# A change to a kernel

A Trainium2 kernel in raw Bass. Each change is traced through the code before it is run; then its result is given, and at the end why.

## The inputs

From the reference program:

~~~python
D_MODEL = 1024
BATCH = 1
SEQ = 512
DEPTH = 1
CHUNK = 64
QBLK = 128
N_MIXERS = 4
N_MEM = 256
ATT_HEADS = 16
ATT_HD = D_MODEL // ATT_HEADS
ML_HEADS = 4
ML_DK = D_MODEL // 2 // ML_HEADS
ML_DV = D_MODEL // ML_HEADS
GLA_HEADS = 4
GLA_DK = D_MODEL // 2 // GLA_HEADS
GLA_DV = D_MODEL // GLA_HEADS
GLA_RANK = 16
GLA_TAU = 16.0
XA_HEADS = 4
XA_HD = D_MODEL // XA_HEADS
D_FF = 2816
CONV_W = 3
DN_ALPHA = (2.0 * DEPTH) ** 0.25
DN_BETA = (8.0 * DEPTH) ** -0.25
LN_EPS = 1e-5
RMS_EPS = 1e-6
FOX_F_BIAS = 2.0
ML_F_BIAS = 3.0
SB_IN = 3 * D_MODEL
FOX_IN = 3 * D_MODEL + ATT_HEADS
ML_WIDTHS = [ML_HEADS * ML_DK, ML_HEADS * ML_DK, ML_HEADS * ML_DV, ML_HEADS * ML_DV, ML_HEADS, ML_HEADS]
GLA_WIDTHS = [GLA_HEADS * GLA_DK, GLA_HEADS * GLA_DK, GLA_HEADS * GLA_DV, GLA_HEADS * GLA_DV, GLA_RANK]
F32 = jnp.float32
HEAD_A = 64
N_HEADS_A = 8
C_A = N_HEADS_A * HEAD_A
R_DECAY = 64
R_ICLR = 64
R_VRES = 32
GN_EPS = HEAD_A * 1e-5
C_B = 512
C_C = 512
N_POOL_GROUPS = 4
def setup_inputs(seed=0):
    out = dict(first_inputs(seed))
    for name, value in second_inputs(seed + 1).items():
        if name != "x":
            out[name + "_2"] = value
    return out
def setup_inputs(seed=0):
    import zlib
    import numpy as np
    out = dict(_drawn_inputs(seed))
    spreads = {}
    factors = {'ffn_conv_b': 4.148,
     'rwkv_w_up_2': 28.766,
     'rwkv_a0_2': 4.333,
     'rwkv_k_k_2': 13.595,
     'rwkv_gn_b_2': 7.606,
     'rwkv_k_a_2': 2.693}
    for name, (base, spread) in spreads.items():
        noise = np.random.default_rng([zlib.crc32(name.encode()), seed]).standard_normal(out[name].shape)
        drawn = base * np.exp(spread * noise) if base else spread * noise
        out[name] = __import__('jax').numpy.asarray(drawn.astype(out[name].dtype))
    for name, factor in factors.items():
        out[name] = (out[name] * factor).astype(out[name].dtype)
    return out
~~~

## The kernel

This version passes the check below. Parts that the changes do not touch are left out, as marked.

~~~python
import numpy as np
from contextlib import ExitStack
import concourse.bass as bass
from concourse import mybir
F32 = mybir.dt.float32
F32R = mybir.dt.float32r
ALU = mybir.AluOpType
ACT = mybir.ActivationFunctionType
P = 128
SEQ = 512
MEM = 256
D = 1024
# ... lines 13 to 15 left out
XA_HEADS = 4
D_FF = 2816
FFB = D_FF // P
NS = SEQ // P
CA = 4
# ... lines 21 to 38 left out
DOWN_UNITS = 3
# ... lines 40 to 49 left out
V_UNITS = [4, 6, 10, 12, 15, 17, 20, 22]
K_UNITS = [7, 25, 27, 30, 32, 35, U0["mem"], U0["mem"] + 1]
V_PAIRS = 4
X_PIECES = [(0, 2), (2, 4), (4, 6), (6, 8)]
VEC_WIDTHS = [("ln_g", 24), ("ln_b", 24), ("ffn_conv", 3 * 2 * FFB), ("ffn_conv_b", 2 * FFB), ("pre", 8), ("post", 8),
              ("mu", 17), ("w0", 4), ("a0", 4), ("k_k", 4), ("k_a", 4), ("r_k", 4), ("gn_w", 4), ("gn_b", 4),
# ... lines 56 to 63 left out
HB = 64
CONST_WIDTHS = [("ident", P), ("mean", P), ("heads", P), ("suffix", P), ("all", P), ("never", P), ("strict", P),
# ... lines 66 to 80 left out
def build_block(nc, w, xT, memT, vec, const, small, pool_count, outT):
    ctx = ExitStack()
    with ctx:
# ... lines 84 to 161 left out
        extra_lo = [at(f"extra_lo{j}", [P, UNIT], kb, F32R) for j, kb in enumerate(EXTRA_AT)]
        extra_stage = [at(f"extra_stage{j}", [P, UNIT], kb) for j, kb in enumerate(EXTRA_AT)]
        extra_hi = [at(f"extra_hi{j}", [P, UNIT], kb + 4, F32R) for j, kb in enumerate(EXTRA_AT)]
        levels = at("levels", [P, len(LEVELS) + 1, HB], 26)
        scan_keep = at("scan_keep", [P, SEQ], 29.5)
        rw_a = at("rw_a", [P, CA, SEQ], A0)
# ... lines 168 to 173 left out
        w_small = at("w_small", [P, 2, SEQ], A0 + 56)
        rw_e = at("rw_e", [P, CA, SEQ], A0 + 60)
        rw_t = at("rw_t", [P, CA, SEQ], A0 + 68)
        lora = at("lora", [P, SEQ], A0 + 84)
        rw_ld = at("rw_ld", [P, CA, SEQ], 80)
        rw_n = at("rw_n", [P, CA, SEQ], 88)
        omm = at("omm", [P, 17], A0 + 88.5)
        rw_b = at("rw_b", [P, CA, SEQ], A0 + 90)
        cen = at("cen", [P, CA, NS], A0 + 88.75)
        oka = at("oka", [P, CA], A0 + 89.5)
        tiny = at("tiny", [P, 1], A0 + 89.75)
        rw_f = at("rw_f", [P, CA, SEQ], 101.5)
# ... lines 186 to 216 left out
        t_hi = [at(f"t_hi{n}", [P, QB, HS], hi, F32R) for n, (hi, lo) in enumerate(T_AT)]
        t_lo = [at(f"t_lo{n}", [P, QB, HS], lo, F32R) for n, (hi, lo) in enumerate(T_AT)]
        t_val = [at(f"t_val{n}", [P, QB, HS], lo) for n, (hi, lo) in enumerate(T_AT)]
        S_AT = (A0 + 88, 24, 28, A0 + 92)
        s_hi = [at(f"s_hi{n}", [P, UNIT // 2], kb, F32R) for n, kb in enumerate(S_AT)]
        s_lo = [at(f"s_lo{n}", [P, UNIT // 2], kb + 2, F32R) for n, kb in enumerate(S_AT)]
        s_val = [at(f"s_val{n}", [P, UNIT // 2], kb + 2) for n, kb in enumerate(S_AT)]
        gates = at("gates", [P, 4, SEQ], A0 + 80)
        bt = at("bt", [P, 4, SEQ], 105.5)
        outs = at("outs", [P, 2, KB, SEQ // 2], 48)
        ps = ctx.enter_context(nc.psum_tensor("ps", [P, 8, 512], F32))
# ... lines 228 to 233 stand in the diff
            return ps[:, 2 + 3 * h:5 + 3 * h, :].rearrange("p b n -> p (b n)")
        def C(name, n=P):
            return con[:, C0[name]:C0[name] + n]
        def V(name, j=0):
            return vcol[:, bass.ds(V0[name] + j, 1)]
        ident = C("ident")
# ... lines 240 to 251 left out
        XO_MEAN, XO_VAR = [6, 4], [7, 5]
# ... lines 253 to 258 left out
        HALF = [slice(0, SEQ // 2), slice(SEQ // 2, SEQ)]
        def xo_cols(n):
            half = XO_PARTS[n][1]
            return slice(0, SEQ) if half is None else HALF[half]
# ... lines 263 to 300 left out
        BEFORE = {s: {n: sum(list(c.values())[:k]) for k, n in enumerate(c)} for s, c in EACH.items()}
        NORMS = {"wo": 0, "xo": 1, "down": 2}
# ... lines 303 to 347 left out
        rw_f_s = sem("rw_f")
        rw_kk_s = sem("rw_kk")
        rw_shifted_s = sem("rw_shifted")
        rw_tanh_s = sem("rw_tanh")
        rw_lora_mm_s = sem("rw_lora_mm")
        rw_sig_s = sem("rw_sig")
        rw_ss_mm_s = sem("rw_ss_mm")
        rw_sqrt_s = sem("rw_sqrt")
        rw_lc_s = sem("rw_lc")
        rw_e_s = sem("rw_e")
        rw_barg_s = sem("rw_barg")
        rw_bmm_s = sem("rw_bmm")
        rw_bonus_s = sem("rw_bonus")
        rw_bcopy_s = sem("rw_bcopy")
# ... lines 362 to 432 left out
        def _(sp):
            sp.dma_start(stage[:, 0, :], w[0]).then_inc(landed[0], 16)
            for a, (k0, k1) in enumerate(X_PIECES):
# ... lines 436 to 494 left out
        def _(pe):
            pe.sem_inc(unit_done, CREDIT)
            def product(out, u, slot, hi, lo, ready=None, blocks=8, k0=0, last_k=None, done=True, between=None):
                pe.wait_ge(wlo_made, 2 * u + 1)
                for k in range(blocks):
                    if k == 4:
                        pe.wait_ge(wlo_made, 2 * u + 2)
                    if between is not None and k in between:
                        between[k]()
                    if ready is not None:
                        pe.wait_ge(*ready(k))
                    if slot is None:
                        wh, wl = unit_hi(u)[:, k * P:(k + 1) * P], unit_lo(u)[:, k * P:(k + 1) * P]
                    else:
                        wh, wl = w_hi[:, slot, k * P:(k + 1) * P], w_lo[:, slot, k * P:(k + 1) * P]
                    first = k0 + k == 0
                    end = k0 + k == (blocks - 1 if last_k is None else last_k)
                    pe.matmul(out, wl, hi(k), start=first, stop=False)
                    pe.matmul(out, wh, lo(k), start=False, stop=False)
                    mm = pe.matmul(out, wh, hi(k), start=False, stop=end)
                if done:
                    mm.then_inc(unit_done, 1)
# ... lines 517 to 542 left out
            def x_rows(k):
                return x_hi[:, k, :]
            def x_rows_lo(k):
# ... lines 546 to 642 left out
            def pair(g):
# ... lines 644 to 648 left out
                product(ps[:, 1, :], u + 1, (u + 1) % RING, x_rows, x_rows_lo)
# ... lines 650 to 664 left out
                product(ps[:, 0, :], u + 3, (u + 3) % RING, x_rows, x_rows_lo,
                        between={5: lambda: later_sums(g, 1), 7: turns})
# ... lines 667 to 680 left out
            product(ps[:, 0, :], U0["wo"] - 1, (U0["wo"] - 1) % RING, x_rows, x_rows_lo)
            def wo_sums():
                for n, (made, key, src) in enumerate(((acc_made, "acc_made", "acc"), (acc2_made, "acc2_made", "acc2"))):
                    pe.wait_ge(made, KB + BEFORE[key]["wo"])
                    pe.matmul(ps[:, 2 + n, :], C("mean"), norm_tile("wo", src)[:], start=True, stop=True).then_inc(sums_done, 1)
# ... lines 686 to 695 left out
            def last_halves(hi, lo):
# ... lines 697 to 711 left out
                for half in range(2):
                    if half:
                        pe.wait_ge(evac, KB + 1 + (EV0["out"] + CREDIT))
                    for n, k in enumerate(PE_TILES):
                        pe.matmul(ps[:, ADD_BANK[half][n], HALF[0]], ident, H[:, k, HALF[half]], start=True, stop=False)
                    for n, k in enumerate(PE_TILES):
                        pe.wait_ge(fin0_s, KB // 2 * half + k // 2 + 1)
                        pe.matmul(ps[:, ADD_BANK[half][n], HALF[0]], ident, Y[:, k, HALF[half]], start=False, stop=True).then_inc(sums_done, 1)
            def half_sums(half):
                o = ps[:, SUM_BANK[half], HALF[0]]
                pe.wait_ge(acc2_made, KB + BEFORE["acc2_made"]["out"])
                pe.matmul(o, C("mean"), acc2[:, HALF[half]], start=True, stop=False)
                pe.wait_ge(sq_made, KB + half + BEFORE["sq_made"]["out"])
                pe.matmul(o, C("mean"), sqv[:, (KB - 1) % 2, HALF[half]], start=False, stop=True).then_inc(sums_done, 1)
            def tile(n, t, hi, lo, between=None):
# ... lines 727 to 731 left out
                product(ps[:, 6 if t == 2 and n != "out" else (u + (n == "wo")) % 2, :], u, u % RING, hi, lo, between=between)
# ... lines 733 to 741 left out
            mem_product(U0["mem"], 4, between={4: wo_sums})
            mem_product(U0["mem"] + 1, 5)
            def xa_scores(h):
# ... lines 745 to 748 left out
                for n, (q, k) in enumerate(((xq_hi, mk_hi), (xq_hi, mk_lo), (xq_lo, mk_hi))):
# ... lines 750 to 765 left out
            def xa_values(h):
# ... lines 767 to 770 left out
                for d in range(2):
                    cols = slice((2 * h + d) * P, (2 * h + d + 1) * P)
                    for n, (v, p) in enumerate(((mv_lo, pT_hi), (mv_hi, pT_hi), (mv_hi, pT_lo))):
# ... lines 774 to 780 left out
            for h in range(XA_HEADS):
                if h == 0:
                    two_products(U0["xq"], x_rows, x_rows_lo, lambda k: (xhi_made, k + 1 + BEFORE["xhi_made"]["wo"]),
                             lambda k: (x_ready, k + 1 + BEFORE["x_ready"]["wo"]))
                for d in range(2 if h else 0):
                    u = U0["xq"] + 2 * h + d
                    pe.wait_ge(evac, EV0["xq"] + 2 * h + d + CREDIT - 1)
                    product(ps[:, u % 2, :], u, u % RING, x_rows, x_rows_lo)
# ... lines 789 to 793 left out
            def xo_sums(half, parts=range(2)):
                for n in parts:
                    made, src, bank = ((acc_made, acc, XO_MEAN[half]), (acc2_made, acc2, XO_VAR[half]))[n]
                    pe.wait_ge(made, BEFORE["acc_made" if n == 0 else "acc2_made"]["xo"] + 8 + 2 * half)
                    pe.matmul(ps[:, bank, HALF[half]], C("mean"), src[:, HALF[half]], start=True, stop=True).then_inc(sums_done, 1)
            def xo_half(t, half, between):
                u, o = U0["xo"] + t, ps[:, XO_BANK[half][t], HALF[half]]
                for k in range(KB):
                    if not half and k % 4 == 0:
                        pe.wait_ge(wlo_made, 2 * u + 1 + k // 4)
                    if k in between:
                        between[k]()
# ... lines 806 to 821 left out
            def halves(u0, banks, key, half, order, ahead):
# ... lines 823 to 832 left out
                for at_n, (n, k) in enumerate(order):
# ... lines 834 to 859 left out
            for l in range(UP_HALVES, UP_BANKS):
                product(ps[:, l, :], U0["up"] + l, (U0["up"] + l) % RING, x_rows, x_rows_lo)
            def up_product(t, i=0):
                pe.wait_ge(ff_conv, UP_TURN * i + (t + 1))
                product(ps[:, t % UP_BANKS, :], UP_TURN * i + (U0["up"] + t), (U0["up"] + t) % RING, x_rows, x_rows_lo)
# ... lines 865 to 869 left out
            def down_tile(t, u, bank, first=False, between=None):
                for c in range(DOWN_UNITS):
                    product(ps[:, bank, :], u + c, (u + c) % RING,
# ... lines 873 to 875 left out
                            between=between if c == DOWN_UNITS - 1 else None)
# ... lines 877 to 884 left out
            def joint_sums():
                for n, (at_n, src) in enumerate(((MU, acc), (VAR, acc2), (GB, acc5), (GY, acc4), (ROOT2, acc3))):
                    pe.wait_ge(acc_made, acc_done(KB - 1, (0, 2, 1, 3, 4)[n]))
                    pe.matmul(joint_place(0, at_n), C("mean"), src[:, HALF[0]], start=True, stop=True).then_inc(sums_done, 1)
            def joint_early():
                for at_n, src in ((MU, acc), (VAR, acc2), (GB, acc5), (GY, acc4), (ROOT2, acc3)):
                    pe.matmul(joint_place(1, at_n), C("mean"), src[:, HALF[1]], start=at_n in (MU, GB, GY), stop=False,
                              skip_group_check=True)
            def joint_late(src, table):
                for at_n, m in table:
                    pe.matmul(joint_place(1, at_n), m, src, start=False, stop=True, skip_group_check=True).then_inc(sums_done, 1)
            def joint_y_sums():
                pe.wait_ge(y_made, BEFORE["y_made"]["down"] + CREDIT + KB + 1)
                joint_late(Y[:, KB - 1, HALF[1]], ((MU, C("mean")), (GB, mean_g[:, 2, :]), (GY, mean_g[:, 1, :])))
            def joint_square_sums():
                pe.wait_ge(sq_made, BEFORE["sq_made"]["down"] + KB + 1)
                joint_late(sqv[:, (KB - 1) % 2, HALF[1]], ((VAR, C("mean")), (ROOT2, mean_g[:, 0, :])))
# ... lines 902 to 915 left out
                    if half:
                        mm.then_inc(unit_done, 1)
                if not half:
                    mm.then_inc(half_tile_s, 1)
            pe.wait_ge(acc_made, BEFORE["acc_made"]["down"] + 1)
            pe.matmul(ps[:, 2, 0:3 * KB], C("mean"), gcol[:, 0:3, :].rearrange("p a n -> p (a n)"), start=True, stop=True).then_inc(sums_done, 1)
# ... lines 922 to 934 stand in the diff
            pe.wait_ge(y_made, BEFORE["y_made"]["down"] + CREDIT + KB)
            joint_early()
            halves(U0["rwkv"], SHIFT_BANK, "pre", 0, FIRST, {FIRST.index((0, 1)): joint_y_sums,
                                 FIRST.index((1, 0)): joint_square_sums,
                                 FIRST.index((2, 0)): lambda: pe.wait_ge(centred, BEFORE["centred"]["down"] + KB),
                                 FIRST.index((3, 0)): lambda: pe.wait_ge(normed, BEFORE["normed"]["down"] + KB),
                                 FIRST.index((4, 0)): lambda: pe.wait_ge(x_scaled, KB)})
# ... lines 942 to 964 stand in the diff
                return tile[rows, j, c * CH:(c + 1) * CH]
            def half(d):
                return slice(HB * d, HB * d + HB)
            def chunk_scores(c, q, bank, n):
                for h in heads_of(q):
                    rows = half(h % 2)
                    o = ps[:, bank + h % 4, :].rearrange("p (a n m) -> p a n m", a=2, n=2)[:, :, n, :]
                    mm = pe.matmul(o, chunk((rw_a, rw_k)[n], h // 2, c, rows),
                                   rw_rkk[rows, h // 2::2 * CA, c * CH:(c + 1) * CH],
# ... lines 974 to 996 left out
            def turn(c):
# ... lines 998 to 1000 left out
                for n, tile in enumerate((rw_a, rw_k, rw_v)):
# ... lines 1002 to 1118 left out
            def level(c, l):
# ... lines 1120 to 1135 left out
                for g in range(2):
# ... lines 1137 to 1143 left out
                    for h in range(4):
                        cols = slice((4 + h) * HB, (5 + h) * HB)
# ... lines 1146 to 1150 left out
            pe.wait_ge(rw_barg_s, CA + 1)
            pe.wait_ge(rw_bcopy_s, 1)
# ... lines 1153 to 1155 left out
            shifted(14, 1)
# ... lines 1157 to 1160 left out
            shifted(15, 1)
            for g in range(2):
                turned_x(0, g)
            shifted(16, 1)
# ... lines 1165 to 1198 left out
            def head_sums(hi, lo):
                for j in range(CA):
                    pe.matmul(ps[:, 4 + j, :], heads_r[:], lo[:, j, :], start=True, stop=False)
                    mm = pe.matmul(ps[:, 4 + j, :], heads_r[:], hi[:, j, :], start=False, stop=True)
                mm.then_inc(gn_mm_s, 1)
# ... lines 1204 to 1206 left out
            head_sums(y_hi, y_lo)
# ... lines 1208 to 1210 left out
            head_sums(sq_hi, sq_lo)
# ... lines 1212 to 1214 left out
            def mix(j):
# ... lines 1216 to 1218 left out
                pe.matmul(ps[:, 2 + j % 2, :], w_small[:, 1, j * P:(j + 1) * P], pld[:, j % 2, :],
                          start=True, stop=True).then_inc(pl_mm_s, 1)
            pe.wait_ge(gn_v_s, 1)
            for j in range(CA):
                for c in range(2):
                    b = U0["pool"] + 2 * j + c
                    pe.wait_ge(evac, EV0["pool"] + 2 * j + c + CREDIT - 1)
                    product(ps[:, b % 2, :], b, b % RING, x_rows, x_rows_lo)
                if j:
                    mix(j - 1)
            def seventh(out, wh, wl, hi, lo, start=False):
                for k in range(QB):
                    cols = slice(k * P, (k + 1) * P)
# ... lines 1232 to 1306 left out
        def _(act):
# ... lines 1308 to 1318 left out
            def take(dst, bank, n, width=SEQ, scale=1.0):
                act.wait_ge(unit_done, n)
                act.activation(dst, ps[:, bank, 0:width], ACT.Copy, scale=scale).then_inc(evac, 1)
# ... lines 1322 to 1328 left out
            act.activation(suffix[:], C("suffix"), ACT.Copy).then_inc(mask_made, 1)
            act.activation(every[:], C("all"), ACT.Copy).then_inc(mask_made, 1)
            act.activation(ident_r[:], ident, ACT.Copy).then_inc(mask_made, 1)
            act.activation(never[:, 0, :], C("never"), ACT.Copy).then_inc(mask_made, 1)
            act.activation(never[:, 1, :], C("never"), ACT.Copy).then_inc(mask_made, 1)
            split_hi(2)
            take(q_sb[:], 1, CREDIT + 1, scale=float(HD_A) ** -0.5)
# ... lines 1336 to 1338 left out
            def take_mem(u, bank, at=MEM):
                act.wait_ge(unit_done, u + CREDIT + 1)
                dst = mem_k[:, K_UNITS.index(u), :] if u in K_UNITS else mem_vT[:, V_UNITS.index(u) % 2, :]
                act.activation(dst, ps[:, bank, at:at + MEM], ACT.Copy).then_inc(evac, 1)
            def pair(g):
                u, last = PAIR_UNIT[g], g == PAIRS - 1
                for h in range(2):
# ... lines 1346 to 1354 left out
                    act.activation(soft[h][:], soft[h][:], ACT.Exp, scale=-1.0).then_inc(sb_ln, 1)
                    act.wait_ge(sb_ln, 3 * (2 * g + h) + 2)
                    act.activation(soft[h][:], soft[h][:], ACT.Ln, bias=1.0).then_inc(sb_ln, 1)
# ... lines 1358 to 1364 left out
                if not last:
                    act.wait_ge(unit_done, u + CREDIT + 2)
                    act.activation(q_hi[:], ps[:, 1, :], ACT.Copy, scale=float(HD_A) ** -0.5)
                    take(q_sb[:], 1, u + CREDIT + 2, scale=float(HD_A) ** -0.5)
# ... lines 1369 to 1406 left out
            def statistics(n, both=True):
# ... lines 1408 to 1411 left out
                act.activation(norm_tile(n, "rstd")[:], norm_tile(n, "rstd")[:], ACT.Ln).then_inc(ln_made, 1)
                act.wait_ge(ln_made, 1 + BEFORE["ln_made"][n])
                act.activation(ps[:, 3, :], norm_tile(n, "rstd")[:], ACT.Exp, scale=-0.5).then_inc(rstd_made, 1)
                if both:
                    split_hi(U0["xq"] + 1 if n == "wo" else U0[n] + UNITS_OF[n] - 1 + AHEAD)
            def scale_shift(n):
                v = KB * NORMS[n]
                with act.Fori(0, KB) as k:
                    act.wait_ge(normed, k + 1 + BEFORE["normed"][n])
                    shift = V("ln_b", v + k)
                    act.activation(x_hi[:, k, :], Y[:, k, :], ACT.Identity, bias=shift).then_inc(xhi_made, 1)
                    act.activation(H[:, k, :], Y[:, k, :], ACT.Identity, bias=shift).then_inc(h_made, 1)
# ... lines 1424 to 1429 left out
            def xa_soft(h):
# ... lines 1431 to 1433 left out
                for t in range(NS):
                    act.activation(prob[:, h % 2, t, :], ps[:, 2 + t // 2, (t % 2) * MEM:(t % 2 + 1) * MEM], ACT.Exp,
                                   bias=soft_max[:, h, t:t + 1], scale=float(D // XA_HEADS) ** -0.5,
# ... lines 1437 to 1468 left out
            def xo_root(half):
                cols = HALF[half]
                act.wait_ge(var_made, half + 1 + BEFORE["var_made"]["xo"])
                act.activation(rstd[:, cols], rstd[:, cols], ACT.Ln).then_inc(ln_made, 1)
                act.wait_ge(ln_made, half + 1 + BEFORE["ln_made"]["xo"])
                act.activation(ps[:, XO_VAR[half], cols], rstd[:, cols], ACT.Exp, scale=-0.5).then_inc(rstd_made, 1)
            def xo_shift(half, k):
                cols, shift = HALF[half], V("ln_b", KB * NORMS["xo"] + k)
                act.wait_ge(normed, KB * half + k + 1 + BEFORE["normed"]["xo"])
                act.activation(x_hi[:, k, cols], Y[:, k, cols], ACT.Identity, bias=shift).then_inc(xhi_made, 1)
                act.activation(H[:, k, cols], Y[:, k, cols], ACT.Identity, bias=shift).then_inc(h_made, 1)
# ... lines 1480 to 1501 left out
            def ff_taken(t, i=0):
# ... lines 1503 to 1505 left out
                act.activation(conv[:, t % UP_BANKS, :], ps[:, t % UP_BANKS, :], ACT.Identity,
                               scale=V("ffn_conv", (4 + t % 2) * FFB + p),
                               bias=V("ffn_conv_b", (t % 2) * FFB + p)).then_inc(evac, 1)
# ... lines 1509 to 1539 left out
            for k in range(KB - 1):
                for c in range(DOWN_UNITS):
                    if c == DOWN_UNITS - 1:
                        down_square(k, slice(0, SEQ), k)
# ... lines 1544 to 1550 left out
            def joint_root(half, n, place):
                at_n = 2 * half + n + 1
                act.wait_ge(var_made, at_n + BEFORE["var_made"]["down"])
                act.activation(rstd[:, HALF[half]], rstd[:, HALF[half]], ACT.Ln).then_inc(ln_made, 1)
                act.wait_ge(ln_made, at_n + BEFORE["ln_made"]["down"])
                act.activation(joint_place(half, place), rstd[:, HALF[half]], ACT.Exp, scale=-0.5).then_inc(rstd_made, 1)
            def h_made_of(half, k):
                act.wait_ge(normed, KB * half + k + 1 + BEFORE["normed"]["down"])
                act.activation(H[:, k, HALF[half]], Y[:, k, HALF[half]], ACT.Identity,
                               bias=V("ln_b", KB * NORMS["down"] + k)).then_inc(h_made, 1)
# ... lines 1561 to 1570 left out
            for k in range(KB):
# ... lines 1572 to 1574 left out
                if k == 0:
                    joint_square(1)
                    act.dma_start(w_small[:], small.rearrange("p (a n) -> p a n", n=SEQ)).then_inc(small_in_s, 16)
# ... lines 1578 to 1595 left out
            def scaled(t):
                b = U0["rwkv"] + t
                dst = rw_rk[:, t - 1, :] if 1 <= t <= 8 else rw_vz[:, t - 9, :] if t else lora[:]
                act.wait_ge(unit_done, b + CREDIT + 1)
                act.activation(dst, ps[:, SHIFT_BANK[t], :], ACT.Identity, scale=omm[:, (t - 1) % 17:(t - 1) % 17 + 1]).then_inc(evac, 1)
            def shifted(t):
                split_hi(U0["rwkv"] + t + 2)
                scaled(t)
            act.wait_ge(rw_cols_s, 3)
            scaled(0)
            act.wait_ge(rw_shifted_s, 1)
# ... lines 1607 to 1625 stand in the diff
            act.activation(rw_L[:], rw_L[:], ACT.Exp, scale=DECAY).then_inc(rw_e_s, 1)
            def key_scaled(j):
                act.wait_ge(rw_shifted_s, 5 + j + 1)
                act.activation(rw_n[:, j, :], rw_k[:, j, :], ACT.Square, scale=V("k_k", j)).then_inc(rw_kk_s, 1)
                act.activation(rw_kk[:, j, :], rw_k[:, j, :], ACT.Identity, scale=V("k_k", j)).then_inc(rw_kk_s, 1)
            shifted(7)
            act.activation(rw_ld[:], rw_ld[:], ACT.Exp, scale=DECAY).then_inc(rw_e_s, 1)
            act.activation(gfac[:], gfac[:], ACT.Exp, scale=DECAY).then_inc(rw_e_s, 1)
            key_scaled(0)
            key_scaled(1)
            shifted(8)
# ... lines 1637 to 1650 stand in the diff
            def scores_taken(c, q, bank):
                act.wait_ge(ch_scored_s, 2 * c + q + 1)
                hs = slice(4 * q, 4 * q + 4)
                act.activation(blk[0:HB, c % 2, hs, 0:HB], ps[HB:P, bank:bank + 4, 2 * P + HB:3 * P], ACT.Copy).then_inc(ch_lower_s, 1)
                act.wait_ge(ch_d_s, 2 * (2 * c + q) + 1)
                act.activation(blk[HB:P, c % 2, hs, :], ps[0:HB, bank:bank + 4, 2 * P:3 * P], ACT.Copy)
# ... lines 1657 to 1700 left out
            def y_taken(c):
                act.wait_ge(ch_ymm_s, c + 1)
                cols = slice(c * CH, (c + 1) * CH)
# ... lines 1704 to 1712 left out
            shifted(14)
            scores_taken(0, 1, 4)
            shifted(15)
            for g in range(2):
                x_first(0, g)
            shifted(16)
# ... lines 1719 to 1757 left out
            act.activation(heads_r[:], C("heads"), ACT.Copy)
# ... lines 1759 to 1766 left out
            for j in range(CA):
                act.activation(rw_L[:, j, :], rw_L[:, j, :], ACT.Identity, bias=V("gn_b", j)).then_inc(gn_act_s, 1)
            act.wait_ge(gn_mm_s, 1)
            act.activation(g_mu[:], ps[:, 4:8, :], ACT.Copy, scale=1.0 / HD_A).then_inc(gn_act_s, 1)
# ... lines 1771 to 1775 left out
            act.activation(g_rs[:], g_rs[:], ACT.Ln).then_inc(gn_act_s, 1)
            act.wait_ge(gn_act_s, CA + 4)
            act.activation(g_rs[:], g_rs[:], ACT.Exp, scale=-0.5).then_inc(gn_act_s, 1)
# ... lines 1779 to 1817 left out
            def pair_hi(u, part):
                slot, cols = u % RING, slice(part * UNIT // 2, (part + 1) * UNIT // 2)
# ... lines 1820 to 1828 left out
            def gate(m, p, d):
                act.wait_ge(st_out_s, 2 * p + d + 3)
                g = gates[:, 2 * (m % 2) + d, :]
                act.activation(g, g, ACT.Sigmoid).then_inc(evac, 1)
            def first_step():
                b = U0["branch"]
                for d in range(2):
                    act.wait_ge(br_taken_s, d + 1)
                    act.wait_ge(unit_done, b + d + CREDIT + 1)
                    act.activation(gates[:, d, :], ps[:, b % 2 if d == 0 else 1 - b % 2, :], ACT.Sigmoid).then_inc(evac, 1)
# ... lines 1839 to 1890 left out
            for j in range(KB - 1):
# ... lines 1892 to 1895 left out
                act.activation(Y[:, j, :], ps[:, b % 2, :], ACT.Identity, scale=V("post", j)).then_inc(evac, 1)
# ... lines 1897 to 1900 left out
            for half in range(2):
# ... lines 1902 to 1907 left out
                act.activation(Y[:, KB - 1, cols], o, ACT.Identity, scale=V("post", KB - 1)).then_inc(evac, 1)
                act.wait_ge(var_made, half + 1 + BEFORE["var_made"]["out"])
                act.activation(rstd[:, cols], rstd[:, cols], ACT.Ln).then_inc(ln_made, 1)
                act.wait_ge(ln_made, half + 1 + BEFORE["ln_made"]["out"])
                act.activation(ps[:, SUM_BANK[half], HALF[0]], rstd[:, cols], ACT.Exp, scale=-0.5).then_inc(rstd_made, 1)
            for half in range(2):
                for n, k in enumerate(PE_TILES):
# ... lines 1915 to 1919 left out
        def _(pool):
            def split_lo(b, i=0, step=0, parts=range(2)):
                for part in parts:
                    cols = slice(part * UNIT // 2, (part + 1) * UNIT // 2)
                    pool.wait_ge(whi_made, 2 * step * i + (2 * b + part + 1))
# ... lines 1925 to 1992 left out
            pool.wait_ge(rw_barg_s, CA)
            pool.wait_ge(rw_e_s, 1)
            for j in range(CA):
                if j == 1:
                    split_lo(U0["rwkv"] + 13)
                pool.tensor_tensor(rw_k[:, j, :], rw_k[:, j, :], rw_e[:, j, :], ALU.mult).then_inc(rw_kt_s, 1)
            for t in range(14, 16):
# ... lines 2000 to 2006 stand in the diff
            pool.wait_ge(levels_in_s, 32)
            def level_mask(l):
                return levels[:, l:l + 1, :].to_broadcast([P, 4, HB])
            def t_first(c, g):
                pool.wait_ge(ch_d_s, 2 * (2 * c + g) + 2)
                T = XT[:, c % 2, g, 1, :, :]
                pool.tensor_tensor(T, T, level_mask(len(LEVELS)), ALU.add).then_inc(ch_t0_s, 1)
            def masked(c, l, g):
# ... lines 2015 to 2019 left out
                hs = slice(4 * g, 4 * g + 4)
                pool.tensor_tensor(Mk[:, hs, :], blk[:, c % 2, hs, 0:HB], level_mask(l), ALU.mult).then_inc(ch_mk_s, 1)
            def triangles(c, q):
                pool.wait_ge(ch_m_s, 2 * c + q + 1)
                pool.tensor_tensor(scr[:, 2 * c + q + 1:2 * c + q + 2], scr[:, 0:1], scr[:, 0:1], ALU.mult)
                hs = slice(4 * q, 4 * q + 4)
# ... lines 2026 to 2074 left out
            def pair_lo(p, n):
                u, part, after = ((0, 0, 3), (1, 1, 1), (0, 1, 4), (1, 0, 2))[n]
                b = U0["branch"] + 3 * p
                slot, cols = (b + u) % RING, slice(part * UNIT // 2, (part + 1) * UNIT // 2)
# ... lines 2079 to 2110 left out
            for half in range(2):
                for n, k in enumerate(POOL_TILES):
# ... lines 2113 to 2115 left out
        def _(dve):
# ... lines 2117 to 2123 left out
            for a, (k0, k1) in enumerate(X_PIECES):
                at_a = slice(k0, k1)
# ... lines 2126 to 2131 left out
            for a in range(2):
                at_a = slice(4 * a, 4 * a + 4)
# ... lines 2134 to 2208 left out
            def scale(n, k):
                dve.wait_ge(centred, k + (1 + BEFORE["centred"][n]))
                dve.scalar_tensor_tensor(out=Y[:, k, :], in0=Y[:, k, :], scalar=V("ln_g", KB * NORMS[n] + k), in1=ps[:, 3, :],
                                         op0=ALU.mult, op1=ALU.mult).then_inc(normed, 1)
            def norm(n):
# ... lines 2214 to 2222 left out
                for k in range(KB):
                    scale(n, k)
# ... lines 2225 to 2253 left out
            def xa_parts(h):
                two = slice(2 * h, 2 * h + 2)
# ... lines 2256 to 2263 left out
                two = slice(2 * h * P, (2 * h + 2) * P)
# ... lines 2265 to 2317 left out
            def xo_scale(half, k):
# ... lines 2319 to 2321 left out
                dve.scalar_tensor_tensor(out=y, in0=y, scalar=V("ln_g", KB * NORMS["xo"] + k), in1=ps[:, XO_VAR[half], HALF[half]],
# ... lines 2323 to 2356 left out
            with dve.Fori(0, FFB // 2) as i:
                for j in range(UP_BANKS):
                    p = 2 * i + j // 2
                    tap = lambda c: V("ffn_conv", (2 * c + j % 2) * FFB + p)
# ... lines 2361 to 2378 left out
            for n, c in enumerate((0, 3, 4)):
                ins = dve.tensor_scalar(mean_g[:, n, :], C("mean"), gcol[:, c, KB - 1:KB], None, ALU.mult)
# ... lines 2381 to 2387 left out
            def joint_add(k, cols, n):
                y, sq = Y[:, k, cols], sqv[:, k % 2, cols]
                dve.wait_ge(y_made, n + 1 + CREDIT + BEFORE["y_made"]["down"])
                for j, (t, src, c) in enumerate(((acc, y, None), (acc5, y, 4), (acc2, sq, None), (acc4, y, 3), (acc3, sq, 0))):
# ... lines 2392 to 2394 left out
                    if c is None:
                        ins = dve.tensor_tensor(t[:, cols], t[:, cols], src, ALU.add)
                    else:
                        ins = dve.scalar_tensor_tensor(out=t[:, cols], in0=src, scalar=gcol[:, c, k:k + 1], in1=t[:, cols],
                                                       op0=ALU.mult, op1=ALU.add)
                    ins.then_inc(acc_made, 1)
            for k in range(KB - 1):
                dve.wait_ge(unit_done, U0["down"] + DOWN_UNITS * (k + 1) + CREDIT)
                joint_y(k, slice(0, SEQ), k % 2, k)
                joint_add(k, slice(0, SEQ), k)
# ... lines 2405 to 2434 left out
            def joint_scale(half, k):
                y = Y[:, k, HALF[half]]
                dve.wait_ge(centred, KB * half + k + 1 + BEFORE["centred"]["down"])
                dve.scalar_tensor_tensor(out=y, in0=y, scalar=V("ln_g", KB * NORMS["down"] + k), in1=joint_place(half, ROOT),
                                         op0=ALU.mult, op1=ALU.mult).then_inc(normed, 1)
            def joint_x(half, k):
                dve.wait_ge(h_made, KB * half + k + 1 + BEFORE["h_made"]["down"])
                dve.wait_ge(rstd_made, 2 * half + 2 + BEFORE["rstd_made"]["down"])
                dve.scalar_tensor_tensor(out=Y[:, k, HALF[half]], in0=H[:, k, HALF[half]], scalar=V("pre", k), in1=joint_place(half, ROOT2),
# ... lines 2444 to 2447 left out
            dve.memset(tiny[:], TINY).then_inc(rw_cols_s, 1)
            dve.tensor_scalar(omm[:], vcol[:, V0["mu"]:V0["mu"] + 17], -1.0, 1.0, ALU.mult, ALU.add).then_inc(rw_cols_s, 1)
            dve.tensor_scalar(oka[:], vcol[:, V0["k_a"]:V0["k_a"] + CA], -1.0, 1.0, ALU.mult, ALU.add).then_inc(rw_cols_s, 1)
# ... lines 2451 to 2481 left out
                    joint_block(1, k + 3)
            def shift(t):
                dst = rw_rk[:, t - 1, :] if 1 <= t <= 8 else rw_vz[:, t - 9, :] if t else lora[:]
                dve.wait_ge(evac, t + (EV0["rwkv"] + CREDIT + 1))
                dve.scalar_tensor_tensor(out=dst[:, 1:SEQ], in0=ps[:, SHIFT_BANK[t], 0:SEQ - 1], scalar=V("mu", (t - 1) % 17),
# ... lines 2487 to 2495 stand in the diff
            dve.wait_ge(link_s, chain[0])
            L = rw_L[:].rearrange("p j (c n) -> p j c n", n=CH)
            link(dve.tensor_scalar(cen[:], L[:, :, :, CH - 1], 0.5, None, ALU.mult))
            Lf = rw_L[:].rearrange("p j (c n) -> p (j c) n", n=CH)
            dve.tensor_tensor(Lf, Lf, cen[:].rearrange("p j c -> p (j c)").unsqueeze(2).to_broadcast([P, CA * NS, CH]),
                              ALU.subtract).then_inc(rw_lc_s, 1)
# ... lines 2502 to 2504 left out
            dve.tensor_tensor(rw_ld[:], rw_L[:], rw_ld[:], ALU.subtract).then_inc(rw_lc_s, 1)
            for t in range(6, 9):
                shift(t)
            dve.wait_ge(rw_f_s, CA)
            dve.wait_ge(rw_kk_s, 2 * CA)
            dve.wait_ge(rw_shifted_s, 9)
            link(dve.tensor_tensor(rw_k, rw_k, rw_f[:], ALU.mult))
            for j in range(CA):
                dve.scalar_tensor_tensor(out=rw_t[:, j, :], in0=rw_r[:, j, :], scalar=V("r_k", j), in1=rw_k[:, j, :],
                                         op0=ALU.mult, op1=ALU.mult).then_inc(rw_barg_s, 1)
            shift(9)
            dve.wait_ge(rw_barg_s, CA)
# ... lines 2517 to 2519 left out
            dve.wait_ge(rw_sqrt_s, 2)
            link(dve.scalar_tensor_tensor(out=rw_kk[:], in0=rw_n[:], scalar=1e12, in1=rw_kk[:], op0=ALU.min, op1=ALU.mult))
            link(dve.tensor_tensor(rw_a[:], rw_a[:], rw_kk[:], ALU.mult))
            link(dve.tensor_tensor(rw_a[:], rw_a[:], rw_e[:], ALU.mult))
            link(dve.scalar_tensor_tensor(out=rw_kk[:], in0=rw_kk[:], scalar=-1.0, in1=rw_ld[:], op0=ALU.mult, op1=ALU.mult))
            dve.sem_inc(rw_barg_s, 1)
# ... lines 2526 to 2528 left out
            def lower(c, q, bank):
                dve.wait_ge(ch_scored_s, 2 * c + q + 1)
                for d in range(2):
                    rows = slice(HB * d, HB * d + HB)
                    if d:
                        dve.wait_ge(ch_lower_s, 2 * c + q + 1)
                    dve.tensor_tensor(XT[rows, c % 2, q, 1, :, :], ps[rows, bank:bank + 4, 2 * P + HB * d:2 * P + HB * d + HB],
                                      levels[rows, 0:1, :].to_broadcast([HB, 4, HB]), ALU.mult).then_inc(ch_d_s, 1)
            def bonus(j):
                dve.wait_ge(rw_bcopy_s, 1)
                dve.wait_ge(rw_shifted_s, 13)
                dve.tensor_tensor(rw_L[:, j, :], rw_b[:, j, :], rw_v[:, j, :], ALU.mult).then_inc(rw_bonus_s, 1)
# ... lines 2541 to 2552 left out
            def update_turned(c, l, g):
# ... lines 2554 to 2559 left out
                for d in range(2):
                    rows = slice(HB * d, HB * d + HB)
                    ins = dve.tensor_tensor(TF[rows, 4 * g:4 * g + 4, HB * d:HB * d + HB], XT[rows, c % 2, g, 1, :, :],
                                            ps[rows, 2 + g, 4 * HB:8 * HB].rearrange("p (h n) -> p h n", n=HB), ALU.add)
# ... lines 2564 to 2583 left out
            def conv_out(t):
                B, Cc, Uu = (cb[:, t % 2, n, :] for n in range(3))
                tap = lambda n: V("conv_w", n * CA + t)
# ... lines 2587 to 2616 left out
            for j in range(CA):
                link(dve.scalar_tensor_tensor(out=rw_r[:, j, :], in0=rw_r[:, j, :], scalar=V("gn_w", j), in1=rw_L[:, j, :],
# ... lines 2619 to 2651 left out
            def pool_out(j):
# ... lines 2653 to 2655 left out
                dve.scalar_tensor_tensor(out=B[:, 2, :], in0=ps[:, 2 + j % 2, :], scalar=V("pool_scale", j),
                                         in1=sg[:, j % 2, :], op0=ALU.mult, op1=ALU.mult).then_inc(pl_out_s, 1)
            dve.wait_ge(pooln_in_s, 16)
            for j in range(CA):
                src = cb[:, j % 2, 0, :]
# ... lines 2661 to 2663 left out
                width, cur, n = 1, src, 0
# ... lines 2665 to 2670 left out
                dve.tensor_tensor(pld[:, j % 2, :], pld[:, j % 2, :], src, ALU.subtract).then_inc(pl_pooled_s, 1)
# ... lines 2672 to 2733 left out
            def last_scale(half, i):
                two = slice(2 * i, 2 * i + 2)
# ... lines 2736 to 2738 left out
            for half in range(2):
# ... lines 2740 to 2746 left out
                two = slice(KB - 2, KB)
# ... lines 2748 to 2790 left out
        np.eye(P, dtype=f32), np.full((P, P), 1.0 / D, f32), (r // HD_A == c // HD_A).astype(f32),
# ... lines 2792 to 2813 left out
~~~

## The check

Each version is built for the chip and then run in the instruction-level simulator with its race detector on. The run must end, and the outputs must be finite and agree with the reference within bounds. A version can fail by a data race, a semaphore race, a deadlock, NaN or inf, wrong values, a read of memory that it has not written, or a refusal by the build. The simulator fills memory that was never written with NaN and refuses most reads of bytes that still belong to an earlier tile.

## Change 1, to the kernel above

~~~diff
--- before.py
+++ after.py
@@ -228,6 +228,10 @@
         quarter = ps[:].rearrange("p b (q n) -> p (b q) n", n=HS)
         def s_place(n, p):
             return (0, 1 + p % 2, 3)[n]
+        def LORA_BANK(part, j):
+            return 4 + 2 * (j % 2) + part
+        def SIG_MADE(part, j):
+            return 4 * (j // 2) + 2 * part + j % 2 + 1
         def together(c, l):
             return l == 4 and c < NS - 1 or c > 0 and l in (2, 3)
         def scores(h):
@@ -922,13 +926,13 @@
             down_half(0)
             pe.wait_ge(y_made, KB - 2 + (BEFORE["y_made"]["down"] + CREDIT))
             down_half(1)
-            def shifted(t0, n):
+            def shifted(t0, n, between=None):
                 for t in range(t0, t0 + n):
                     b, bank = U0["rwkv"] + t, SHIFT_BANK[t]
                     before = [x for x in range(t) if SHIFT_BANK[x] == bank]
                     if before:
                         pe.wait_ge(rw_shifted_s, before[-1] + 1)
-                    product(ps[:, bank, :], b, None, x_rows, x_rows_lo)
+                    product(ps[:, bank, :], b, None, x_rows, x_rows_lo, between=between)
             FIRST = [(0, 0), (0, 1), (0, 2), (1, 0), (1, 1), (1, 2)] + [(n, k) for k in range(3, KB) for n in range(2)] +                 [(n, k) for n in range(2, 5) for k in range(KB)]
             SECOND = [(n, k) for k in range(4) for n in range(5)] + [(n, k) for n in range(5) for k in range(4, KB)]
             pe.wait_ge(evac, EV0["rwkv"] + CREDIT)
@@ -942,23 +946,37 @@
             halves(U0["rwkv"], SHIFT_BANK, "pre", 1, SECOND, {})
             pe.wait_ge(small_in_s, 16)
             pe.wait_ge(rw_tanh_s, 1)
-            for part in range(2):
-                for j in range(CA):
-                    if part:
-                        pe.wait_ge(rw_sig_s, j + 1)
-                    pe.matmul(ps[:, 4 + j, :], w_small[64 * part:64 * part + 64, 0, j * P:(j + 1) * P],
-                              lora[64 * part:64 * part + 64, :], start=True, stop=True).then_inc(rw_lora_mm_s, 1)
-            shifted(5, 5)
+            def lora_products(q):
+                for j in (2 * q, 2 * q + 1):
+                    for part in range(2):
+                        rows = slice(64 * part, 64 * part + 64)
+                        mm = pe.matmul(ps[:, LORA_BANK(part, j), :], w_small[rows, 0, j * P:(j + 1) * P], lora[rows, :],
+                                       start=True, stop=True)
+                    mm.then_inc(rw_lora_mm_s, 1)
+            def lora_second():
+                pe.wait_ge(rw_sig_s, 4)
+                lora_products(1)
+            lora_products(0)
+            shifted(5, 1, {5: lora_second})
+            shifted(6, 4)
             pe.wait_ge(rw_sig_s, 8)
-            for j in range(CA):
-                pe.wait_ge(rw_kk_s, 2 * j + 2)
-                pe.matmul(ps[:, 4 + j, :], C("heads"), rw_n[:, j, :], start=True, stop=True).then_inc(rw_ss_mm_s, 1)
-            shifted(10, 1)
+            def head_sums(src, j):
+                for turned in range(2):
+                    for r in (slice(0, 64), slice(64, 128)):
+                        o = slice(64 - r.start, 128 - r.start) if turned else r
+                        mm = pe.matmul(ps[o, 4 + j + turned, :], C("heads")[r, r], src[r, j + turned, :], start=True, stop=True)
+                return mm
+            for j in (0, 2):
+                pe.wait_ge(rw_kk_s, 2 * j + 4)
+                mm = head_sums(rw_n, j)
+            mm.then_inc(rw_ss_mm_s, 1)
+            shifted(10, 2)
             pe.wait_ge(rw_sqrt_s, 1)
-            for j in range(CA):
-                pe.wait_ge(rw_barg_s, j + 1)
-                pe.matmul(ps[:, 4 + j, :], C("heads"), rw_t[:, j, :], start=True, stop=True).then_inc(rw_bmm_s, 1)
-            shifted(11, 3)
+            for j in (0, 2):
+                pe.wait_ge(rw_barg_s, j + 2)
+                mm = head_sums(rw_t, j)
+            mm.then_inc(rw_bmm_s, 1)
+            shifted(12, 2)
             def heads_of(q):
                 return range(4 * q, 4 * q + 4)
             def chunk(tile, j, c, rows=slice(0, P)):
@@ -1607,19 +1625,20 @@
             act.activation(lora[0:64, :], lora[0:64, :], ACT.Tanh).then_inc(rw_tanh_s, 1)
             for t in range(1, 5):
                 scaled(t)
-            for part, (dst, bias) in enumerate(((rw_ld, "w0"), (rw_a, "a0"))):
-                if part:
+            for q in range(2):
+                for part, (dst, bias) in enumerate(((rw_ld, "w0"), (rw_a, "a0"))):
+                    for j in (2 * q, 2 * q + 1):
+                        act.wait_ge(rw_lora_mm_s, j + 1)
+                        act.activation(dst[:, j, :], ps[:, LORA_BANK(part, j), :], ACT.Sigmoid, bias=V(bias, j)).then_inc(rw_sig_s, 1)
+                if not q:
                     split_hi(U0["rwkv"] + 6)
-                for j in range(CA):
-                    act.wait_ge(rw_lora_mm_s, 4 * part + j + 1)
-                    act.activation(dst[:, j, :], ps[:, 4 + j, :], ACT.Sigmoid, bias=V(bias, j)).then_inc(rw_sig_s, 1)
-            for j in range(CA):
-                act.wait_ge(rw_sig_s, CA + j + 1)
-                act.activation(rw_f[:, j, :], rw_a[:, j, :], ACT.Identity, bias=oka[:, j:j + 1],
-                               scale=V("k_a", j)).then_inc(rw_f_s, 1)
             act.preload_act_table_set("natural_log_exp_and_others")
             shifted(5)
             shifted(6)
+            for j in range(CA):
+                act.wait_ge(rw_sig_s, SIG_MADE(1, j))
+                act.activation(rw_f[:, j, :], rw_a[:, j, :], ACT.Identity, bias=oka[:, j:j + 1],
+                               scale=V("k_a", j)).then_inc(rw_f_s, 1)
             act.wait_ge(rw_lc_s, 2)
             act.activation(rw_e[:], rw_L[:], ACT.Exp, scale=-DECAY).then_inc(rw_e_s, 1)
             act.wait_ge(rw_e_s, 1)
@@ -1637,14 +1656,19 @@
             key_scaled(2)
             key_scaled(3)
             shifted(9)
-            act.wait_ge(rw_ss_mm_s, CA)
-            act.activation(rw_n[:], ps[:, 4:8, :], ACT.Ln, bias=tiny[:]).then_inc(rw_sqrt_s, 1)
+            act.wait_ge(rw_ss_mm_s, 1)
+            act.activation(rw_n[:, 0::2, :], ps[:, 4:8:2, :], ACT.Ln, bias=tiny[:])
+            act.activation(rw_n[0:64, 1::2, :], ps[64:128, 5:8:2, :], ACT.Ln, bias=tiny[64:128])
+            act.activation(rw_n[64:128, 1::2, :], ps[0:64, 5:8:2, :], ACT.Ln, bias=tiny[0:64]).then_inc(rw_sqrt_s, 1)
             act.wait_ge(rw_sqrt_s, 1)
             act.activation(rw_n[:], rw_n[:], ACT.Exp, scale=-0.5).then_inc(rw_sqrt_s, 1)
             shifted(10)
-            act.wait_ge(rw_bmm_s, CA)
-            act.activation(rw_b[:], ps[:, 4:8, :], ACT.Copy).then_inc(rw_bcopy_s, 1)
-            for t in range(11, 14):
+            shifted(11)
+            act.wait_ge(rw_bmm_s, 1)
+            act.activation(rw_b[:, 0::2, :], ps[:, 4:8:2, :], ACT.Copy)
+            act.activation(rw_b[0:64, 1::2, :], ps[64:128, 5:8:2, :], ACT.Copy)
+            act.activation(rw_b[64:128, 1::2, :], ps[0:64, 5:8:2, :], ACT.Copy).then_inc(rw_bcopy_s, 1)
+            for t in range(12, 14):
                 shifted(t)
             def blocks(bank, a, b):
                 return ps[:, bank, a:b].rearrange("p (h n) -> p h n", n=HB)
@@ -2000,7 +2024,7 @@
                 split_lo(U0["rwkv"] + t)
             pool.wait_ge(rw_barg_s, CA + 1)
             pool.wait_ge(rw_kt_s, CA)
-            pool.wait_ge(rw_bmm_s, CA)
+            pool.wait_ge(rw_bmm_s, 1)
             pool.memset(TF[:], 0.0).then_inc(ch_zero_s, 1)
             pool.memset(scr[:], 0.0).then_inc(ch_zero_s, 1)
             pool.wait_ge(ch_zero_s, 2)
@@ -2487,9 +2511,9 @@
                                          in1=dst[:, 1:SEQ], op0=ALU.mult, op1=ALU.add).then_inc(rw_shifted_s, 1)
             for t in range(5):
                 shift(t)
-            dve.wait_ge(rw_sig_s, 4)
             dve.wait_ge(levels_in_s, 32)
             for j in range(CA):
+                dve.wait_ge(rw_sig_s, SIG_MADE(0, j))
                 dve.tensor_tensor_scan(rw_L[:, j, :], scan_keep[:], rw_ld[:, j, :], 0.0, ALU.mult, ALU.add).then_inc(link_s, 1)
             shift(5)
             chain[0] += CA
~~~

### Trace

1. Hunks in order.
 - Two helpers: `LORA_BANK` (banks 4 to 7) and `SIG_MADE` (a value of `rw_sig_s`).
 - `shifted` on PE gains `between`.
 - PE: the lora products run in two pairs. The second pair sits inside unit 5. The "heads" products become 64x64 tiles, with odd j landing in swapped halves. `rw_ss_mm_s` and `rw_bmm_s` now count to 1 and `rw_lora_mm_s` to 4. Unit 11 moves ahead of the `rw_t` sums.
 - ACT: sigmoids reordered, `rw_f` moved behind `shifted(6)`, Ln and Copy each split in three, `shifted(11)` moved before the `rw_bmm_s` wait.
 - Pool waits `rw_bmm_s` for 1.
 - DVE waits per scan instead of `rw_sig_s` 4.

2. Helpers by hand. `LORA_BANK(part, j)` gives 4,5 for j=0, 6,7 for j=1, 4,5 for j=2 and 6,7 for j=3. ACT's sigmoid order is (part 0: j 0,1), (part 1: j 0,1), (part 0: j 2,3), (part 1: j 2,3), counting 1 to 8. `SIG_MADE(0, j)` yields 1,2,5,6 and `SIG_MADE(1, j)` yields 3,4,7,8. All eight match the increments.

3. Is the sigmoid source complete? `mm.then_inc(rw_lora_mm_s, 1)` is on part 1 only, while ACT reads the part 0 bank too. The Trainium skill says matmuls start and complete in program order, concurrent tiles included, so the increment covers part 0. ACT waits `j + 1`, at most 4, and PE makes 4. The two row tiles of one j target different banks (4 and 5, or 6 and 7), so no bank is shared between row tiles here.

4. Reuse of banks 4 to 7 by j=2,3. `lora_second` has `pe.wait_ge(rw_sig_s, 4)`, and those four sigmoids read banks 4, 6, 5 and 7. The overwrite is ordered.

5. Does `lora_second` hit unit 5's open accumulation bank? `SHIFT_BANK` is left out. However, the old code issued `shifted(5, 5)` right after the part 1 products and only then waited `rw_sig_s` 8; a bank among 4 to 7 for unit 5 would have collided with unread lora sums. So unit 5 uses another bank. The lora products' `start=True` clears bits only in their own bank, so unit 5's partial sum keeps its bits.

6. Deadlock around unit 5. PE at k=5 needs `rw_sig_s` 4, which needs `rw_lora_mm_s` 2, already issued by `lora_products(0)`. ACT then runs `split_hi(U0["rwkv"] + 6)`; even if hidden waits there want unit 5, PE finishes unit 5 without more from ACT, since the weights of unit 5 come before those of unit 6 in split order. ACT's q=1 needs `rw_lora_mm_s` 3 and 4, which PE gives mid unit 5. DVE's scans 2 and 3 need values 5 and 6, and `shift(5)` follows. ACT's `shifted(5)` needs unit 5 only. No cycle.

7. Scans. The removed wait was `rw_sig_s` 4. Of `rw_ld`, scan j reads only `rw_ld[:, j, :]`, whose sigmoid carries exactly `SIG_MADE(0, j)`. `link_s` still rises by CA. Could an early `rw_L` write strike `w_small` or `lora` still being read? The old part 1 products also read both while scans could run, so no new overlap of those tensors arises.

8. `rw_f` moved later. Its reader has `dve.wait_ge(rw_f_s, CA)`, and the multiplication into `rw_a` comes after that on DVE. ACT reaches it after `scaled(6)`, which needs unit 6. PE gets there with split 6 done and any earlier shift in that bank available from DVE. `rw_lc_s` on DVE does not need `rw_f`. No cycle; `oka` was made before `rw_cols_s` 3.

9. `head_sums(src, j)` for j=0. turned 0 writes `ps[0:64, 4]` from rows 0:64 and `ps[64:128, 4]` from rows 64:128. turned 1: r.start=0 gives o=64:128 in bank 5, and r.start=64 gives o=0:64. For j=2 the same goes to banks 6 and 7. `C("heads")[r, r]` is a block of ones because `heads` is `r // HD_A == c // HD_A`; the cross blocks were zero, so the sums are equal. lhsT and rhs share their start partitions, 0 or 64, and outputs start at 0 or 64: legal tiles.

10. Can the two row tiles collide in bank 4? They run at (0,0) and (64,64). The Trainium skill's PSUM page quotes the vendor that different row tiles may not access one bank at once, which reads as a hit. Yet the measured error there is for one bank x 32-partition quadrant, each bank in each partition is a separate RAM, and different quadrants may be accessed together. Here the outputs are partitions 0-63 and 64-127, disjoint quadrants, and `start=True` clears bits only in quadrants written. On the measured rule this is clean. On a reading by whole bank it would be flagged, so some doubt remains.

11. Waits of `head_sums`. `rw_kk_s` is asked for 4 and 8; `key_scaled` adds 2 per j, so after j=1 it is 4 and after j=3 it is 8. `rw_barg_s` is asked for 2 and 4, one per `rw_t` tile. `rw_sig_s` 8 frees banks 4 to 7 first. The single increment on the last matmul covers all eight by completion order.

12. ACT's split Ln. Banks `4:8:2` are 4,6 and `5:8:2` are 5,7. `rw_n[0:64, 1::2]` takes `ps[64:128, 5:8:2]`, undoing the swap, and the other half mirrors it. `bias=tiny[64:128]` follows the input partitions, all TINY. ACT already moves between halves in `blk[0:HB, ...]` from `ps[HB:P, ...]`. Only the third has an increment; ACT is strict FIFO, and its in-order finish serves the Exp's own wait and PE's `rw_sqrt_s` 1. All `rw_n` matmul reads are done by `rw_ss_mm_s` 1.

13. Unit 11 before `rw_sqrt_s`. Could its bank be one of 4 to 7, still being read by Ln? The old code ran `shifted(11, 3)` after the `rw_t` sums with no `rw_bcopy_s` wait, so its bank is elsewhere. Its weights come from `split_hi(U0+11)` in ACT's `shifted(9)`, before the `rw_ss_mm_s` wait. If it waits on an earlier shift, DVE's `shift(9)` has its evac by then; lines holding `shift(10)` are left out, but `rw_sqrt_s` 2 needs nothing after the first sums.

14. ACT's `shifted(11)` needs unit 11, issued before the `rw_t` sums; Pool's `split_lo(U0+13)` gets its split from here. Evac order stays 10, 11, 12, 13. The copy waits `rw_bmm_s` 1, and `rw_bcopy_s` rises once, as `bonus` and PE expect.

15. Names: the later `def head_sums(hi, lo)` rebinds after both early uses, all immediate calls. Pool's `rw_bmm_s` 1 still means all `rw_t` sums are done. Any other waits on the reduced counts lie in unprinted lines.

16. Weighing: counts, banks and halves all agree, and no wait cycle appears. The riskiest new access is the diagonal pair of row tiles writing one bank, closed by `o = ... if turned else r`, which keeps their partitions in different quadrants. The forecast is a pass, with a bank conflict as the main alternative.

Verdict before the run: it passes the check (chance of passing: 79 in 100).

### Result

The version passed the check. It also gave the right result on a Trainium2 chip.

## Why change 1 passed

A near version deadlocked:

~~~text
DeadlockException: Deadlock detected!
simulate(): machine quiescent with 64 timeline(s) still parked — deadlock:
  core 0 I-10438: parked on SemWait { wait: SyncWait { sync_type: semaphore, id: 197, ant_name: Some("ch_x0mm"), wait_mode: sem_ge_imm, wait_value: Some(1), wait_reg: None }, receive_overhead_ns: 8 }
  core 0 I-11948: parked on SemWait { wait: SyncWait { sync_type: semaphore, id: 184, ant_name: Some("rw_bmm"), wait_mode: sem_ge_imm, wait_value: Some(4), wait_reg: None }, receive_overhead_ns: 35 }
[cut]
~~~

From that version to this one:

~~~diff
--- before.py
+++ after.py
@@ -2025,5 +2025,5 @@
             pool.wait_ge(rw_barg_s, CA + 1)
             pool.wait_ge(rw_kt_s, CA)
-            pool.wait_ge(rw_bmm_s, CA)
+            pool.wait_ge(rw_bmm_s, 1)
             pool.memset(TF[:], 0.0).then_inc(ch_zero_s, 1)
             pool.memset(scr[:], 0.0).then_inc(ch_zero_s, 1)
~~~

PE used to raise `rw_bmm_s` once per j, four times in all. Now `mm.then_inc(rw_bmm_s, 1)` stands after the loop `for j in (0, 2):`, so the printed PE code raises it once. Every wait on that count had to follow. ACT's became `act.wait_ge(rw_bmm_s, 1)`, and Pool's became `pool.wait_ge(rw_bmm_s, 1)`. The Pool line is the easiest to miss, because it sits far from the products.

The near version differs from this one only there: it kept `pool.wait_ge(rw_bmm_s, CA)`, with `CA = 4`. Its message shows I-11948 parked on `rw_bmm` with wait value 4, which one increment cannot meet. Pool then never reaches `pool.memset(TF[:], 0.0)` and the chunk work behind it. I-10438, parked on `ch_x0mm` value 1, is likely a victim downstream; its lines are left out.

The value 1 still means that all eight `rw_t` products are done, since the increment rides on the last one and the Trainium skill says that matmuls complete in program order. The deciding rule, that a wait's value must be one the increments can reach, comes from the code and the message.

The trace in hindsight. Steps 11, 14 and 15 decided it: one increment on the last of eight matmuls, with ACT's and Pool's waits both at 1.

Step 15 leaves other waits on the reduced counts to unprinted lines; the pass shows that none blocks this run. The doubt in step 10, two row tiles in one bank on different quadrants, is settled for this run by the simulator pass and, separately, by the right result on the chip.

Steps 5, 7 and 13 inferred banks or addresses from the old order, because `SHIFT_BANK` and some placements are left out. Step 6 guessed the split order. Step 12 stretched the strict FIFO of ACT's queue to completion order.

To carry over. When a change merges several increments of a semaphore into one, list every wait on that semaphore on every engine, and check that each value can still be reached and still covers all the merged work.
